# A change to a kernel

A Trainium2 kernel in raw Bass. Each change is traced through the code before it is run; then its result is given, and at the end why.

## The inputs

From the reference program:

~~~python
D_MODEL = 1024
BATCH = 1
SEQ = 256
DEPTH = 2
DEC_BATCH = 8
DEC_SEQ = 4
PAST_LEN = 1024
PAGE_SIZE = 128
HEAD_DIM = 64
DIL_PAIRS = ((128, 1), (512, 4), (2048, 16))
N_DIL = len(DIL_PAIRS)
H_A = D_MODEL // 2 // HEAD_DIM
H_B = D_MODEL // 2 // HEAD_DIM
H_BKV = 2
G_B = H_B // H_BKV
SWA_WINDOW = 128
H_R = 4
DK_R = D_MODEL // H_R
DV_R = 2 * DK_R
RET_CHUNK = 128
D_FF = 4 * D_MODEL
ROPE_THETA = 10000.0
BLOCK = 128
NORM_EPS = 1e-6
GN_EPS = 1e-5
NEG_INF = -1e30
N_EVEN = (DEPTH + 1) // 2
N_ODD = DEPTH // 2
A_COLS = N_DIL * 3 * H_A * HEAD_DIM
B_Q = H_B * HEAD_DIM
B_KV = H_BKV * HEAD_DIM
MIX_IN = A_COLS + B_Q + 2 * B_KV
MIX_OUT = (H_A + H_B) * HEAD_DIM
RET_QK = H_R * DK_R
RET_V = H_R * DV_R
RET_IN = 2 * RET_QK + 2 * RET_V
kernel_name = 'hybrid_dilated_swa_retention_decoder_step'
_drawn_inputs = setup_inputs
def setup_inputs(seed: int = 0) -> dict:
    key = jax.random.key(seed)
    ks = jax.random.split(key, 15)
    def nrm(k, shape, scale):
        return jax.random.normal(k, shape, jnp.float32) * scale
    return {
        'x_prompt': nrm(ks[0], (BATCH, SEQ, D_MODEL), 1.0),
        'x_sample': nrm(ks[1], (DEC_BATCH, DEC_SEQ, D_MODEL), 1.0),
        'cache_dil_w128': nrm(ks[2], (N_EVEN, DEC_BATCH, min(DIL_PAIRS[0][0], PAST_LEN), 2, H_A, HEAD_DIM), 1.0),
        'cache_dil_w512': nrm(ks[3], (N_EVEN, DEC_BATCH, min(DIL_PAIRS[1][0], PAST_LEN), 2, H_A, HEAD_DIM), 1.0),
        'cache_dil_w2048': nrm(ks[4], (N_EVEN, DEC_BATCH, min(DIL_PAIRS[2][0], PAST_LEN), 2, H_A, HEAD_DIM), 1.0),
        'cache_swa': nrm(ks[5], (N_EVEN, DEC_BATCH, min(SWA_WINDOW, PAST_LEN), 2, H_BKV, HEAD_DIM), 1.0),
        'state_ret': nrm(ks[6], (N_ODD, DEC_BATCH, H_R, DK_R, DV_R), 0.5),
        'norm_gains': 1.0 + nrm(ks[7], (DEPTH, 4, D_MODEL), 0.05),
        'w_in_mix': nrm(ks[8], (N_EVEN, D_MODEL, MIX_IN), D_MODEL ** -0.5),
        'w_out_mix': nrm(ks[9], (N_EVEN, MIX_OUT, D_MODEL), MIX_OUT ** -0.5),
        'attn_sinks': nrm(ks[10], (N_EVEN, H_B), 1.0),
        'w_in_ret': nrm(ks[11], (N_ODD, D_MODEL, RET_IN), D_MODEL ** -0.5),
        'w_out_ret': nrm(ks[12], (N_ODD, RET_V, D_MODEL), RET_V ** -0.5),
        'w_ff1': nrm(ks[13], (DEPTH, D_MODEL, D_FF), D_MODEL ** -0.5),
        'w_ff2': nrm(ks[14], (DEPTH, D_FF, D_MODEL), D_FF ** -0.5),
    }
def setup_inputs(seed=0):
    import zlib
    import numpy as np
    out = dict(_drawn_inputs(seed))
    spreads = {}
    factors = {}
    for name, (base, spread) in spreads.items():
        noise = np.random.default_rng([zlib.crc32(name.encode()), seed]).standard_normal(out[name].shape)
        drawn = base * np.exp(spread * noise) if base else spread * noise
        out[name] = __import__('jax').numpy.asarray(drawn.astype(out[name].dtype))
    for name, factor in factors.items():
        out[name] = (out[name] * factor).astype(out[name].dtype)
    return out
~~~

## The kernel

This version passes the check below. Parts that the changes do not touch are left out, as marked.

~~~python
from contextlib import ExitStack
import numpy as np
import concourse.bass as bass
from concourse import mybir
F32 = mybir.dt.float32
F32R = mybir.dt.float32r
ALU = mybir.AluOpType
ACT = mybir.ActivationFunctionType
ds = bass.ds
P = 128
D = 1024
KT = D // P
SEQ = 256
NB, NT = 8, 4
NS = NB * NT
T = SEQ + NS
PAST = 1024
HD = 64
HALF = HD // 2
NH = 8
NG = 3
DILS = (1, 4, 16)
WINS = (128, 512, 2048)
NBR = NG + 1
NHR, DK, DV = 4, 256, 512
# ... lines 26 to 34 left out
NEG = -1e30
SCALE = HD ** -0.5
# ... lines 37 to 45 left out
KSLOTS = 2
N_CUNIT = 16
N_Q, N_KV, N_BKV, N_MIXOUT, N_FF, N_RETIN, N_RETOUT = 8, 12, 1, 4, 16, 24, 8
# ... lines 49 to 59 left out
Q_ORDER = (1, 2, 0, 3)
# ... lines 61 to 69 stand in the diff
RET_ORDER = (_head_strips(0) + _head_strips(1) + (16, 17) + _head_strips(2) + (18, 19) + _head_strips(3)
# ... lines 71 to 84 left out
N_RUN_ROWS = 4
N_RUN_OUT = 11
HALF_COUNT = (1, 3, 4, 6)
C_GAIN = 0
C_SINKP = C_GAIN + 64
# ... lines 90 to 94 left out
N_COL = C_HEAD + 4
GAMMA = [1.0 - 2.0 ** (-5.0 - h) for h in range(NHR)]
def build_program(nc, wst, x_in, cols, trig, mats, pmask, dmask, rmask, qkdec, kcache, vcache, state,
                  x_out, k_out, v_out, pstate_out, sstate_out):
    with ExitStack() as ctx:
        def sem(name):
            return ctx.enter_context(nc.semaphore(name))
        def sb(name, shape, dt=F32, scope=ctx):
            return scope.enter_context(nc.sbuf_tensor(name, shape, dt))
# ... lines 104 to 109 left out
        hH_rows = sb("hH", [P, KT, T + ROW_PAD], F32R)
        hL_rows = sb("hL", [P, KT, T + ROW_PAD], F32R)
        hH, hL = hH_rows[:, :, 0:T], hL_rows[:, :, 0:T]
        y = sb("y", [P, KT, T])
        sqacc = sb("sqacc", [P, 4, T])
        sq, acc = sqacc[:, 0:2, :], sqacc[:, 2:4, :]
        norms = sb("norms", [P, 4, T])
# ... lines 117 to 119 left out
        trigs = sb("trigs", [P, 4, T])
        trig_sb, trigR = trigs[:, 0:2, :], trigs[:, 2:4, :]
        col = sb("col", [P, N_COL])
        scratch = sb("scratch", [P, 1])
        mat = sb("mat", [P, 7, P])
        NVT = 4 * NG + 1
        with ExitStack() as mix:
            qT = sb("qT", [P, 4 * NBR, T], F32, mix)
            kT = sb("kT", [P, 4 * NBR, T], F32, mix)
            vtok = sb("vtok", [P, 2, NVT * P], F32, mix)
            vnew = tmp[:, :, :].rearrange("p a t -> p (a t)")[:, 0:NH * HD]
            pm = sb("pm", [P, NBR, 2 * P], F32, mix)
            dm = sb("dm", [P, CW], F32, mix)
# ... lines 133 to 139 stand in the diff
            sp_sb = y[:, :, :].rearrange("p k t -> p (k t)").rearrange("p (g c) -> p g c", g=NG_D)
# ... lines 141 to 151 stand in the diff
                at = (vtok_flat[:, 512 * i:512 * i + 512] if i < 6
                      else (tmp if i == 6 else norms[:, 0:2, :]).rearrange("p a t -> p (a t)")[:, 0:512])
# ... lines 154 to 196 left out
        banks = ctx.enter_context(nc.psum_tensor("banks", [P, 8, 512], F32))
        def G(j):
            return banks[:, 2 * (j % 2):2 * (j % 2) + 2, 0:T]
        def pair(u):
# ... lines 201 to 203 left out
        def both(a):
            return a.unsqueeze(1).broadcast_to([P, 2, T])
        ident, mean_d, mean_v = mat[:, 0, :], mat[:, 1, :], mat[:, 2, :]
# ... lines 207 to 225 stand in the diff
            p = at - S_RETIN
# ... lines 227 to 233 stand in the diff
        def gain(layer, norm, k):
            c = C_GAIN + (4 * layer + norm) * KT + k
            return col[:, c:c + 1]
        cols_in, mats_in, x_landed, trig_in, mask_in, rmask_in = map(
            sem, ("cols_in", "mats_in", "x_landed", "trig_in", "mask_in", "rmask_in"))
        w_landed = [sem(f"w_landed{i}") for i in range(RAWS)]
        h_round, l_split, strip_used = map(sem, ("h_round", "l_split", "strip_used"))
        g_dve, y_copied, g_act = map(sem, ("g_dve", "y_copied", "g_act"))
        hx_round, hx_split = map(sem, ("hx_round", "hx_split"))
        sq_sum, ms_done, rms_done, rs_done = map(sem, ("sq_sum", "ms_done", "rms_done", "rs_done"))
        t_done, x_done = map(sem, ("t_done", "x_done"))
# ... lines 245 to 250 stand in the diff
        o_round, o_split, q_zero, q_spread = map(sem, ("o_round", "o_split", "q_zero", "q_spread"))
        c_landed = [sem(f"c_landed{i}") for i in range(10)]
        pick_round, pick_split = sem("pick_round"), sem("pick_split")
        c_used, v_new, d_newmasked, v_stored2 = map(sem, ("c_used", "v_new", "d_newmasked", "v_stored2"))
        d_newT, d_newcopied, d_newrow, d_masked, d_max, d_max2, d_negmax, d_exp, d_l, d_norm, d_pturned, d_ptcopied = map(
            sem, ("d_newT", "d_newcopied", "d_newrow", "d_masked", "d_max", "d_max2", "d_negmax", "d_exp", "d_l",
                  "d_norm", "d_pturned", "d_ptcopied"))
        d_ocopA, d_ocopB, d_oturned = map(sem, ("d_ocopA", "d_ocopB", "d_oturned"))
# ... lines 259 to 262 left out
        mix_round, mix_split = sem("mix_round"), sem("mix_split")
        d_valcopied = sem("d_valcopied")
# ... lines 265 to 279 left out
        block = ctx.enter_context(nc.Block())
# ... lines 281 to 298 left out
        def _(sp):
# ... lines 300 to 312 left out
            def key_load(k):
                hf, g, j = k // 8, k // CL % NG_D, k % CL
                sp.dma_start(cslot(k), kcache[4 * g:4 * g + 4, j, :, CPART * hf:CPART * hf + CPART].rearrange("n p k -> p n k")
                             ).then_inc(c_landed[C_AT[k]], 16)
# ... lines 317 to 329 left out
            for s in range(RAWS, S_MIXOUT):
                sp.wait_ge(l_split, s - RAWS + 1)
                sp.dma_start(raw[:, s % RAWS, :], wst[MIX_ORDER[s]]).then_inc(w_landed[s % RAWS], 16)
                if s == RAWS:
                    sp.dma_start(dm[:, :], dmask[:, 0:CW]).then_inc(mask_in, 16)
                if s == RAWS + 1:
                    sp.wait_ge(trigR_done, 1)
# ... lines 337 to 345 stand in the diff
            sp.wait_ge(l_split, 20)
            value_load(0)
            for k in (1, 2):
                sp.wait_ge(c_used, 12 + k)
# ... lines 350 to 411 left out
        def _(pool):
# ... lines 413 to 417 left out
            for i, br in enumerate(Q_ORDER):
                pool.wait_ge(rope_out, 1 + 2 * (2 * i + 2))
                for s in range(2):
                    for h in range(4):
                        r = slice(32 * h, 32 * h + 32)
                        nc.gpsimd.tensor_copy(
                            qz(br, s)[r].rearrange("p z (n s t h) -> p z n s t h", n=NB, s=2, t=NT)[:, :, :, s, :, h],
                            qT[r, 4 * br + 2 * s:4 * br + 2 * s + 2, SEQ:T].rearrange(
                                "p z (n t) -> p z n t", t=NT)).then_inc(q_spread, 1)
            pool.wait_ge(g_dve, GBUF + USER[18] + 1)
            pool.dma_start(v_out[:, 0:8, :], vT[:, 0:8, :]).then_inc(v_stored, 16)
# ... lines 429 to 435 stand in the diff
            nc.gpsimd.memset(kpad[:, :, :, :], 0.0).then_inc(r_zero, 1)
# ... lines 437 to 452 left out
        def _(pe):
# ... lines 454 to 467 left out
            def run(n):
                for _ in range(n):
                    nc.tensor.matmul(banks[:, 2, 0:T], wL[:, S_MIXOUT % 2, 0:P], wL[:, S_MIXOUT % 2, 0:T], start=True, stop=True)
# ... lines 471 to 597 left out
            def turn_new():
                pe.wait_ge(d_newcopied, 1)
                for g in range(NG_D):
                    mm = nc.tensor.transpose(banks[:, 7, 256 + g * P:256 + g * P + P], nt_sb[:, g * P:g * P + P], ident)
                mm.then_inc(d_newrow, 1)
            def turn_v(i, bank):
# ... lines 604 to 610 stand in the diff
                    for i in ii:
                        if i == 6 and c:
                            continue
# ... lines 614 to 617 left out
            for p in range(S_MIXOUT):
# ... lines 619 to 631 left out
                if p == 15:
# ... lines 633 to 701 stand in the diff
                if g:
                    pe.wait_ge(d_ptcopied, 3 * g)
                for i in range(NKT + 1):
                    at = (i * P if i < NKT - 1 else CD + 96 if i == NKT - 1 else CD)
                    w = P if i < NKT else 96
                    bank = (1, 7, 0)[i // 4]
                    mm = nc.tensor.transpose(banks[0:w, bank, i % 4 * P:i % 4 * P + P], sp_sb[:, g, at:at + w], ident)
                at = SROW - NS
                mm = nc.tensor.matmul(banks[96:P, 0, 0:P], sp_sb[:, g, at:at + NS], ident, start=True, stop=True)
# ... lines 711 to 717 stand in the diff
                    mm = nc.tensor.matmul(out[32 * q:32 * q + 32, :], st_sb[:, g, CD + 32 * q:CD + 32 * q + 32],
                                          cslot(N_CUNIT + k)[:, q, :].rearrange("p (k f d) -> p k f d", k=2, f=4)[:, :, 0, :],
                                          start=False, stop=True, skip_group_check=True)
                mm.then_inc(c_used, 1)
            def new_values(g):
                nc.tensor.matmul(banks[:, 7, :], st_sb[0:96, g, CW:SROW], vnew[0:96, :], start=True, stop=False,
                                 skip_group_check=True)
            def cached_values(k):
                g, i, n = k // 8, V_PART[k % 8], N_CUNIT + k
                pe.wait_ge(c_landed[C_AT[n]], 16 * (C_AT[:n].count(C_AT[n]) + 1))
                for q in range(4):
                    mm = nc.tensor.matmul(banks[32 * q:32 * q + 32, 7, :], st_sb[:, g, i * P + 32 * q:i * P + 32 * q + 32],
                                          cslot(n)[:, q, :], start=False, stop=i == NKT - 2, skip_group_check=True)
                mm.then_inc(c_used, 1)
            def turn_o(g):
                pe.wait_ge(d_ocopA, g + 1)
                pe.wait_ge(d_ocopB, g + 1)
                if g:
                    pe.wait_ge(pick_split, 8 * g)
# ... lines 737 to 743 stand in the diff
            pe.wait_ge(v_tok, 4)
            scores(0)
            pe.wait_ge(g_dve, GBUF + USER[20] + 1)
# ... lines 747 to 753 stand in the diff
            pe.wait_ge(v_tok, 7)
            pe.wait_ge(v_new, 2)
# ... lines 756 to 793 stand in the diff
                    turn_o(0)
# ... lines 795 to 801 stand in the diff
                    pe.wait_ge(g_act, j - 1)
                product(S_MIXOUT + j, S_MIXOUT + j, G(j), hH, hL, half=j == N_MIXOUT - 1)
# ... lines 804 to 1012 left out
        def _(act):
# ... lines 1014 to 1131 left out
            nc.scalar.activation(vnew[0:96, :], banks[0:96, 7, :], ACT.Copy).then_inc(v_new, 1)
            copy_v(6, 0)
# ... lines 1134 to 1159 stand in the diff
                nc.scalar.activation(st_sb[:, g, 0:512], banks[:, 1, :], ACT.Copy).then_inc(d_ptcopied, 1)
                if g == 0:
                    nc.scalar.activation(st_sb[:, g, 512:CW], banks[:, 7, :], ACT.Copy).then_inc(d_ptcopied, 1)
            def round_mix(half):
                if half == 0:
                    arrived, loads = landed(S_MIXOUT)
                    act.wait_ge(arrived, 16 * loads)
                    act.wait_ge(c_used, N_CUNIT + 6)
                c = slice(half * HALF_STRIP, half * HALF_STRIP + HALF_STRIP)
                nc.scalar.activation(wH[:, S_MIXOUT % 2, c], raw[:, S_MIXOUT % RAWS, c],
# ... lines 1170 to 1176 stand in the diff
            def pick_act(g, pairs):
                act.wait_ge(d_oturned, g + 1)
                for hp in pairs:
# ... lines 1180 to 1212 stand in the diff
                if j == 0:
# ... lines 1214 to 1335 left out
        def _(dve):
# ... lines 1337 to 1471 left out
            nc.vector.tensor_tensor(trigR[:, :, :], trig_sb[:, :, :], both(rs_pre[:, :]), ALU.mult).then_inc(trigR_done, 1)
            dve.wait_ge(trigR_done, 1)
            def rope(p, rj, to, t0):
                rotate(p, USER[p], USER[p], rj, lambda z: to[:, t0 + z:t0 + z + 1, :], p if p >= 2 else None,
                       mix_bank(USER[p]))
# ... lines 1477 to 1482 stand in the diff
                for g in range(NG_D):
                    new, newm = banks[:, 7, 256 + g * P:256 + g * P + P], dm_new[:, g * P:g * P + P]
                    for a, (c, w) in enumerate(((slice(CD, CD + 96), slice(0, 96)), (slice(SROW - NS, SROW), slice(96, P)))):
                        nc.vector.tensor_tensor_reduce(out=sp_sb[:, g, c], in0=new[:, w], in1=newm[:, w], scale=1.0,
                                                       scalar=-3e38, op0=ALU.add, op1=ALU.max,
                                                       accum_out=dsm[:, g, 2 + a:3 + a]).then_inc(d_newmasked, 1)
            def old_masks(g):
# ... lines 1490 to 1494 left out
                sm = dsm[:, g, :]
# ... lines 1496 to 1528 left out
            for i in range(6):
                p = P_V + i
                dve.wait_ge(strip_used, p + 1)
# ... lines 1532 to 1537 stand in the diff
                    old_masks(0)
                if p == 18:
                    decode_norm(0)
                if p == 19:
# ... lines 1542 to 1591 stand in the diff
                nc.vector.tensor_copy(st_sb[:, g, 512:CW], banks[:, 7, :]).then_inc(d_valcopied, 1)
            def copy_o_samples(g):
# ... lines 1594 to 1600 stand in the diff
                c = slice(half * HALF_STRIP, half * HALF_STRIP + HALF_STRIP)
                nc.vector.tensor_tensor(wL[:, S_MIXOUT % 2, c], raw[:, S_MIXOUT % RAWS, c],
                                        wH[:, S_MIXOUT % 2, c].bitcast(F32),
                                        ALU.subtract).then_inc(l_split if half else mix_split, 1)
            def pick_dve(g, pairs):
                dve.wait_ge(pick_round, 8 * g + 2 * (pairs[-1] + 1))
                for hp in pairs:
                    for e in range(2):
# ... lines 1609 to 1632 stand in the diff
            residual(0, S_FF1A - 1, 1, 0, 2)
# ... lines 1634 to 1835 left out
    for half in (HALF, DK // 2):
# ... lines 1837 to 1844 left out
    rows = [(diff >= 0) & (diff <= w) & (diff % dil == 0) for w, dil in zip(WINS, DILS)]
    rows.append((diff >= 0) & (diff <= 127))
    pm = np.where(np.stack(rows, axis=1), 0.0, NEG).astype(np.float32)
# ... lines 1848 to 1864 left out
    sm = np.where(okk, g ** np.maximum(ti % 4 - pp % 4, 0), 0.0) / 16
# ... lines 1866 to 1872 left out
    col = np.zeros((P, N_COL), np.float32)
# ... lines 1874 to 1880 left out
    for tb in range(2):
# ... lines 1882 to 1907 left out
    pm, dm, rm, dec = _masks()
# ... lines 1909 to 1929 left out
    rows = []
# ... lines 1931 to 1937 left out
~~~

## The check

Each version is built for the chip and then run in the instruction-level simulator with its race detector on. The run must end, and the outputs must be finite and agree with the reference within bounds. A version can fail by a data race, a semaphore race, a deadlock, NaN or inf, wrong values, a read of memory that it has not written, or a refusal by the build. The simulator fills memory that was never written with NaN and refuses most reads of bytes that still belong to an earlier tile. The race detector takes semaphore waits and drains, with what follows from them, as order. Queue order serves between TensorE's matmuls and transposes, except in the row-tile case below; on another engine it does not order a compute instruction's write after an earlier compute instruction's read, whatever the distance. It also counts as data races, when nothing orders them, two engines on one PSUM bank and 32-partition quadrant, reads included; two matmuls from different row tiles of one tiling mode into one bank and quadrant; and two Pool instructions in which different Q7 cores both read or both write the same 16 partitions, the cores being counted from each operand's start partition. A wait on an engine's compute instruction covers its earlier compute instructions. Most reads of SBUF or PSUM bytes last written under another tensor's name are refused, padding included.

## Change 1, to the kernel above

~~~diff
--- before.py
+++ after.py
@@ -61,9 +61,14 @@
 MIX_ORDER = (2, 3, 4, 5, 0, 1, 6, 7, 20, 8, 9, 12, 13, 16, 17, 10, 11, 14, 15, 18, 19)
 P_BKV, P_K, P_V = 8, 9, 15
 USER = tuple(range(10)) + (11,) + tuple(range(13, 23))
-K_AT = tuple(range(3, 15)) + (18, 18, 19, 19)
+K_AT = (4, 4, 6, 6, 8, 8, 10, 10, 12, 12, 14, 14, 18, 18, 19, 19)
 C_AT = 7 * (8, 9) + (1, 2) + (3, 8, 9, 0, 5, 7, 1, 2, 4, 6, 3, 8, 9, 0, 4, 6)
 V_STEP = ((), (1, 2), (3, 4), (5, 6, 7), (), (9, 10, 11), (12, 13, 14), (15,), ())
+TILES = (((1, 0), (0, 0), (2, 0), (0, 1)), ((0, 0), (1, 1), (0, 1), (2, 1)))
+MASK_AT = (2, 1)
+N_STEP = 4
+N_A = 4 * N_STEP
+N_PAIR = 2 * N_STEP
 V_PART = (NKT - 1,) + tuple(range(NKT - 1))
 def _head_strips(h):
     return 4 + h, h, 8 + 2 * h, 9 + 2 * h
@@ -133,7 +138,9 @@
             dm_new = trig_sb[:, 0, 0:NG_D * P]
             cache_sb = sb("cache_sb", [P, KSLOTS, 4 * CPART], F32, mix)
             vT = sb("vT", [P, NVT, T], F32, mix)
-            small = sb("small", [P, 4, 10], F32, mix)
+            small = sb("small", [P, 64], F32, mix)
+            small_b = small[:, 0:32].rearrange("p (a c) -> p a c", a=4)
+            small_a = small[:, 32:64].rearrange("p (a c) -> p a c", a=8)
             ob_sb = dm[:, :].rearrange("p (g c) -> p g c", g=NG_D)
             dsm = tmp[:, :, :].rearrange("p a t -> p (a t)")[:, 512:512 + 20 * NG_D].rearrange("p (g c) -> p g c", g=NG_D)
             nt_sb = acc.rearrange("p a t -> p (a t)")[:, 0:NG_D * P]
@@ -141,11 +148,15 @@
             st_sb = sp_sb
             kz = y[:, 0, :]
             vT_flat = vT[:, :, :].rearrange("p a t -> p (a t)")
-            PW = 9 * P
-            p_bufs = [vT_flat[:, 0:PW], vT_flat[:, PW:2 * PW], sqacc[:, :, :].rearrange("p a t -> p (a t)"),
-                      norms[:, :, :].rearrange("p a t -> p (a t)")]
-            pt_bufs = [a.rearrange("p (b c) -> p b c", b=3)
-                       for a in (vT_flat[:, 2 * PW:3 * PW], trigs[:, :, :].rearrange("p a t -> p (a t)"))]
+            PA, PW = 9 * P, 4 * P
+            p_bufs = [a[:, i * PW:i * PW + PW]
+                      for a in (vT_flat[:, 0:PA], vT_flat[:, PA:2 * PA], sqacc[:, :, :].rearrange("p a t -> p (a t)"),
+                                norms[:, :, :].rearrange("p a t -> p (a t)")) for i in range(2)]
+            pt_bufs = [a[:, i * PW:i * PW + PW]
+                       for a in (vT_flat[:, 2 * PA:3 * PA], trigs[:, :, :].rearrange("p a t -> p (a t)")) for i in range(2)]
+            pm_flat = pm[:, :, :].rearrange("p a c -> p (a c)")
+            def parity(a):
+                return a.rearrange("p (i b) -> p b i", b=2)
             vtok_flat = vtok[:, :, :].rearrange("p a t -> p (a t)")
             def qz(br, s):
                 i = 2 * br + s
@@ -207,19 +218,21 @@
         MS = banks[:, 7, 0:T]
         MSC, TOKENS = banks[:, 7, 0:3], (0, P, T - P)
         eps, gn_eps = col[:, C_EPS:C_EPS + 1], col[:, C_GNEPS:C_GNEPS + 1]
-        S26 = banks[:, 2:7, :].rearrange("p a c -> p (a c)")
         def late(u):
-            if u >= NH:
-                return banks[:, 2 + u % 2, 0:256]
-            return S26[:, 0:768] if u % 2 == 0 else S26[:, 1792:2560]
+            return banks[:, 2 + u % 2, 0:256]
         def early(u):
-            if u >= NH:
-                return banks[:, 2 + u % 2, 256:384]
-            return S26[:, 768:1152] if u % 2 == 0 else S26[:, 1408:1792]
-        def rounds(u):
-            return 3 * (u + 1) if u < NH else 3 * NH + u - NH + 1
-        def o_bank(p):
-            return banks[:, 4, P:P + SEQ]
+            return banks[:, 2 + u % 2, 256:384]
+        def units(p):
+            return range(4 * p, 4 * p + 4) if p < N_STEP else range(N_A + 2 * (p - N_STEP), N_A + 2 * (p - N_STEP) + 2)
+        def pairs_of(p):
+            return (2 * p, 2 * p + 1) if p < N_STEP else (N_PAIR + p - N_STEP,)
+        def o_part(p):
+            return banks[:, 6, p % 3 * P:p % 3 * P + P] if p < N_PAIR else banks[:, 6, 0:SEQ]
+        def o_rows(to, p):
+            if p < N_PAIR:
+                return parity(to[:, 2 * (p // 4) + p % 2, 0:SEQ])[:, p // 2 % 2, :]
+            return to[:, 4 + p - N_PAIR, 0:SEQ]
+        WINDOW = banks[:, 6, 3 * P:4 * P]
         def out_y(j):
             return banks[:, OUT_BANK[j]:OUT_BANK[j] + 2, 0:T]
         def raw_slot(at):
@@ -227,7 +240,7 @@
             return 1 + (p - RET_RAW) % 3 if RET_RAW <= p < N_RETIN else at % RAWS
         def own_head(g, hp, e):
             r = slice(64 * e, 64 * e + 64)
-            src = banks[r, 5:7, hp * P:hp * P + P].rearrange("p m (n s t h) -> p m n s t h", n=4, s=2, t=NT)
+            src = banks[r, 4:6, hp * P:hp * P + P].rearrange("p m (n s t h) -> p m n s t h", n=4, s=2, t=NT)
             return (lambda dst: dst[r, :, SEQ + 16 * g:SEQ + 16 * g + 16].rearrange(
                         "p (m k) (n t) -> p m k n t", m=2, t=NT)[:, :, hp, :, :],
                     src[:, :, :, hp // 2, :, 2 * (hp % 2) + e])
@@ -245,6 +258,7 @@
         rope_mul, rope_out, trigR_done, kz_done, sel_done = map(
             sem, ("rope_mul", "rope_out", "trigR_done", "kz_done", "sel_done"))
         v_turned, v_tok, k_stored, v_stored = map(sem, ("v_turned", "v_tok", "k_stored", "v_stored"))
+        mask_made = sem("mask_made")
         scored, masked, max_scaled, negmax, exp_done, l_done, p_norm, p_turned, pt_copied, pv_done = map(sem, (
             "scored", "masked", "max_scaled", "negmax", "exp_done", "l_done", "p_norm", "p_turned", "pt_copied",
             "pv_done"))
@@ -337,9 +351,10 @@
                     sp.dma_start(dm_new[:, :], dmask[:, CW:CW + NG_D * P]).then_inc(mask_in, 16)
                 if s == RAWS + 2:
                     sp.dma_start(pm[:, :, :], pmask).then_inc(mask_in, 16)
-                if K_AT[0] + 5 <= s <= K_AT[11] + 5:
-                    sp.wait_ge(c_used, s - 6 - KSLOTS + 1)
-                    key_load(s - 6)
+                for k in range(KSLOTS, 14):
+                    if K_AT[k - KSLOTS] + 5 == s:
+                        sp.wait_ge(c_used, k - KSLOTS + 1)
+                        key_load(k)
             for s in (17, 18):
                 sp.wait_ge(l_split, s + 1)
                 key_load(s - 3)
@@ -429,7 +444,7 @@
             pool.wait_ge(g_dve, GBUF + USER[20] + 1)
             pool.dma_start(v_out[:, 8:NVT, :], vT[:, 8:NVT, :]).then_inc(v_stored2, 16)
             pool.wait_ge(rope_out, 1 + 2 * 4 * NBR)
-            pool.wait_ge(pv_done, NH)
+            pool.wait_ge(pv_done, N_PAIR + 4)
             pool.dma_start(k_out, kT[:, :, :]).then_inc(k_stored, 16)
             pool.wait_ge(strip_used, S_RETIN)
             nc.gpsimd.memset(vpad[:, :, :, :], 0.0).then_inc(r_zero, 1)
@@ -604,7 +619,8 @@
                 for c in range(2 if i < 6 else 1):
                     for tb in range(2):
                         at = tb * 256 + c * P
-                        mm = nc.tensor.transpose(banks[:, bank, at:at + P], vT[:, 2 * i + c, tb * P:tb * P + P], ident)
+                        rows = vT[:, 2 * i + c, tb * P:tb * P + P] if i == 6 else parity(vT[:, 2 * i + c, 0:SEQ])[:, tb, :]
+                        mm = nc.tensor.transpose(banks[:, bank, at:at + P], rows, ident)
                 mm.then_inc(v_turned, 1)
             def turn_new_v(ii):
                 for c in range(2):
@@ -633,69 +649,62 @@
                     new_scores()
                 if p == 16:
                     turn_new()
-            def branches(u):
-                return list(range(NG)) if u < NH else [NG]
-            def score(u, br, out, qq, kk, z):
-                j = u % NH
-                r = slice(32 * (j % 4), 32 * (j % 4) + 32)
-                t = (2 * br + j // 4) * 2 + z
-                return nc.tensor.matmul(out, qT[r, t, qq], kT[r, t, kk], start=z == 0, stop=z == 1)
-            def scores(p):
-                pair = (2 * p, 2 * p + 1)
-                if p:
-                    pe.wait_ge(masked, 4 * p)
-                if p == 0:
+            def scores(w):
+                if w:
+                    pe.wait_ge(masked, 4 * w)
+                else:
                     pe.wait_ge(d_masked, 2 * NG_D)
-                for a, br in enumerate(branches(2 * p)):
+                quad, block = w // 2, w % 2
+                for a, (br, keys) in enumerate(TILES[block]):
                     for z in range(2):
-                        for u in pair:
-                            score(u, br, late(u)[:, a * 256:a * 256 + 256], slice(P, 2 * P), slice(0, 2 * P), z)
-                for a, br in enumerate(branches(2 * p)):
-                    if a == 2 and p >= 2:
-                        pe.wait_ge(o_split, p - 1)
+                        t = (2 * br + quad) * 2 + z
+                        for i in range(4):
+                            r = slice(32 * i, 32 * i + 32)
+                            mm = nc.tensor.matmul(banks[:, 2 + i, a * P:a * P + P], parity(qT[r, t, 0:SEQ])[:, block, :],
+                                                  parity(kT[r, t, 0:SEQ])[:, keys, :], start=z == 0, stop=z == 1)
+                            if (a, z) == (3, 1):
+                                mm.then_inc(scored, 1)
+            def window_scores(p):
+                pe.wait_ge(masked, N_A + 4 * p)
+                for out, qq, kk in ((late, slice(P, 2 * P), slice(0, 2 * P)), (early, slice(0, P), slice(0, P))):
                     for z in range(2):
-                        for u in pair:
-                            if p < 4 and u % 2 and a == 0:
-                                continue
-                            mm = score(u, br, early(u)[:, a * P:a * P + P], slice(0, P), slice(0, P), z)
-                            if z and a == len(branches(u)) - 1 and (u % 2 == 0 or p >= 4):
+                        for u in (2 * p, 2 * p + 1):
+                            r = slice(32 * (u % 4), 32 * (u % 4) + 32)
+                            t = (2 * NG + u // 4) * 2 + z
+                            mm = nc.tensor.matmul(out(u), qT[r, t, qq], kT[r, t, kk], start=z == 0, stop=z == 1)
+                            if z and out is early:
                                 mm.then_inc(scored, 1)
-            def last_scores(p):
-                pe.wait_ge(scored, 2 * p + 1)
-                for z in range(2):
-                    mm = score(2 * p + 1, 0, early(2 * p + 1)[:, 0:P], slice(0, P), slice(0, P), z)
-                mm.then_inc(scored, 1)
-            def turn_p(u, a):
-                n = len(branches(u))
-                i = rounds(u) - n + a
-                if a == 0:
-                    pe.wait_ge(p_norm, 2 * (u + 1))
-                if i >= 2:
-                    pe.wait_ge(pt_copied, i - 1)
-                bank = i % 2
-                if i == 1:
-                    pe.wait_ge(d_ocopB, 1)
-                if u == NH + 1:
-                    pe.wait_ge(d_ocopB, 2)
-                for c, at in enumerate((n * 256 + a * P, a * 256, a * 256 + P)):
-                    mm = nc.tensor.transpose(banks[:, bank, c * P:c * P + P], p_bufs[u % 4][:, at:at + P], ident)
+            def turn_p(u):
+                pe.wait_ge(p_norm, u + 1 if u < N_A else N_A + 2 * (u - N_A + 1))
+                if u < 2:
+                    pe.wait_ge(d_ptcopied, 3 + u + 1)
+                else:
+                    pe.wait_ge(pt_copied, u - 1)
+                for c, at in enumerate((0, P, 2 * P, 3 * P) if u < N_A else (2 * P, 0, P)):
+                    mm = nc.tensor.transpose(banks[:, u % 2, c * P:c * P + P], p_bufs[u % 8][:, at:at + P], ident)
                 mm.then_inc(p_turned, 1)
             def pv(p):
-                pe.wait_ge(pt_copied, rounds(2 * p + 1))
-                if p:
+                pe.wait_ge(pt_copied, 2 * (p + 1))
+                if p == N_PAIR:
+                    pe.wait_ge(o_split, N_PAIR)
+                elif p > N_PAIR:
                     pe.wait_ge(o_split, p)
-                if p < 3:
-                    pe.wait_ge(masked, 4 * (p + 2))
-                br_ = branches(2 * p)
-                for a, br in enumerate(br_):
+                elif p >= 3:
+                    pe.wait_ge(o_split, p - 2)
+                if p < N_PAIR:
+                    for a, (br, keys) in enumerate(TILES[p // 2 % 2]):
+                        for e in range(2):
+                            v0 = 4 * br * P + (4 * (p // 4) + 2 * (p % 2) + e) * HD
+                            mm = nc.tensor.matmul(o_part(p)[64 * e:64 * e + 64, :], vtok[:, keys, v0:v0 + HD],
+                                                  pt_bufs[2 * (p % 2) + e][:, a * P:a * P + P], start=a == 0, stop=a == 3)
+                else:
                     for half in range(2):
                         for e in range(2):
-                            j = (2 * p + e) % NH
-                            v0 = 4 * br * P + (j * HD if br < NG else j // 4 * HD)
+                            v0 = 4 * NG * P + (p - N_PAIR) // 2 * HD
                             c = slice(0, 2 * P) if half == 0 else slice(P, 2 * P)
-                            mm = nc.tensor.matmul(o_bank(p)[64 * e:64 * e + 64, c], vtok[:, half, v0:v0 + HD],
-                                                  pt_bufs[e][:, a, 0:2 * P] if half == 0 else pt_bufs[e][:, a, 2 * P:3 * P],
-                                                  start=a == 0 and half == 0, stop=a == len(br_) - 1 and half == 1)
+                            at = pt_bufs[2 * (p % 2) + e][:, 0:2 * P] if half == 0 else pt_bufs[2 * (p % 2) + e][:, 2 * P:3 * P]
+                            mm = nc.tensor.matmul(o_part(p)[64 * e:64 * e + 64, c], vtok[:, half, v0:v0 + HD], at,
+                                                  start=half == 0, stop=half == 1)
                 mm.then_inc(pv_done, 1)
             def turn_d(g):
                 pe.wait_ge(d_norm, 2 * g + 2)
@@ -711,7 +720,11 @@
                 mm.then_inc(d_pturned, 1)
             def window_values(g):
                 k = 8 * g
-                out = banks[:, 1, 3 * P:4 * P]
+                out = WINDOW
+                if g:
+                    pe.wait_ge(d_ocopB, g)
+                else:
+                    pe.wait_ge(d_ptcopied, 3)
                 nc.tensor.matmul(out, st_sb[96:P, g, CW:SROW], vnew[96:P, 0:P], start=True, stop=False, skip_group_check=True)
                 pe.wait_ge(c_landed[C_AT[N_CUNIT + k]], 16 * (C_AT[:N_CUNIT + k].count(C_AT[N_CUNIT + k]) + 1))
                 for q in range(4):
@@ -737,7 +750,7 @@
                 for m in range(2):
                     for hp in range(4):
                         at = (sp_sb if m == 0 else ob_sb)[:, g, hp * P:hp * P + P]
-                        mm = nc.tensor.transpose(banks[:, 5 + m, hp * P:hp * P + P], at, ident)
+                        mm = nc.tensor.transpose(banks[:, 4 + m, hp * P:hp * P + P], at, ident)
                 mm.then_inc(d_oturned, 1)
             pe.wait_ge(d_masked, 2 * NG_D)
             turn_new_v(range(4))
@@ -747,7 +760,6 @@
             turn_v(4, 0)
             turn_v(5, 1)
             turn_new_v((4, 5)).then_inc(v_turned, 1)
-            last_scores(0)
             pe.wait_ge(v_tok, 5)
             turn_v(6, 0)
             turn_new_v((6,)).then_inc(v_turned, 1)
@@ -756,38 +768,32 @@
             turn_d(0)
             scores(1)
             turn_d(1)
-            last_scores(1)
+            window_values(0)
             for p in range(1, NH + 1):
                 ahead = list(V_STEP[p])
-                if 1 < p < NH:
+                if 1 < p < N_STEP:
                     scores(p)
-                for e in range(2):
-                    u = 2 * (p - 1) + e
-                    for a in range(len(branches(u))):
-                        if u == 0 and a == 0:
-                            pe.wait_ge(d_ptcopied, 3 + 1)
-                        turn_p(u, a)
-                        if u == 0 and a == 0:
-                            pe.wait_ge(d_ptcopied, 3 + 2)
-                            window_values(0)
-                            pe.wait_ge(d_valcopied, 1)
-                            new_values(0)
-                        if 1 < p < 4 and e == 0 and a == 0:
-                            last_scores(p)
-                        if ahead and a == 1:
-                            cached_values(ahead.pop(0))
-                    if ahead and p > 4:
+                if N_STEP <= p < NH:
+                    window_scores(p - N_STEP)
+                for e, u in enumerate(units(p - 1)):
+                    turn_p(u)
+                    if u == 0:
+                        pe.wait_ge(d_valcopied, 1)
+                        new_values(0)
+                    if ahead and e % 2:
                         cached_values(ahead.pop(0))
-                    if p == NH:
-                        pe.wait_ge(p_norm, 4 * NH)
-                        pe.wait_ge(mix_split, 1)
-                        run(N_RUN_ROWS)
-                pv(p - 1)
+                    if ahead and p > N_STEP and not e:
+                        cached_values(ahead.pop(0))
+                if p == NH:
+                    pe.wait_ge(mix_split, 1)
+                    run(N_RUN_ROWS)
+                for i in pairs_of(p - 1):
+                    pv(i)
+                    if ahead:
+                        cached_values(ahead.pop(0))
                 if p == NH:
                     run(N_RUN_OUT)
-                for k in ahead:
-                    cached_values(k)
-                if p == 4:
+                if p == N_STEP:
                     pe.wait_ge(d_ocopA, 1)
                     new_values(1)
                     window_values(1)
@@ -795,7 +801,7 @@
                 if p == 7:
                     turn_o(1)
             pe.wait_ge(pick_split, 8 * NG_D)
-            pe.wait_ge(o_split, NH)
+            pe.wait_ge(o_split, N_PAIR + 4)
             pe.wait_ge(mix_split, 1)
             for j in range(N_MIXOUT):
                 if j >= 2:
@@ -1134,26 +1140,27 @@
             act.wait_ge(v_turned, 9)
             nc.scalar.activation(vnew[96:P, 0:P], banks[96:P, 7, 0:P], ACT.Copy).then_inc(v_new, 1)
             def exps(u):
-                n = 3 if u < NH else 1
                 act.wait_ge(negmax, u + 1)
-                sm, p = small[:, u % 4, :], p_bufs[u % 4]
-                for b, c in ((0, slice(0, n * 256)), (1, slice(n * 256, n * 384))):
+                p = p_bufs[u % 8]
+                if u < N_A:
+                    sm = small_a[:, u % 8, :]
+                    nc.scalar.activation(p, p, ACT.Exp, bias=sm[:, 1:2], scale=SCALE,
+                                         accum_out=sm[:, 2:3]).then_inc(exp_done, 1)
+                    return
+                sm = small_b[:, u % 4, :]
+                for b, c in ((0, slice(0, 256)), (1, slice(256, 384))):
                     nc.scalar.activation(p[:, c], p[:, c], ACT.Exp, bias=sm[:, 2 + b:3 + b],
                                          scale=SCALE, accum_out=sm[:, 4 + b:5 + b]).then_inc(exp_done, 1)
-                if u >= NH:
-                    nc.scalar.activation(sm[:, 6:8], sm[:, 2:4], ACT.Exp,
-                                         bias=col[:, C_SINKP + u:C_SINKP + u + 1]).then_inc(exp_done, 1)
+                sink = C_SINKP + NH + u - N_A
+                nc.scalar.activation(sm[:, 6:8], sm[:, 2:4], ACT.Exp, bias=col[:, sink:sink + 1]).then_inc(exp_done, 1)
             def copy_pt(u):
-                n = 3 if u < NH else 1
-                for a in range(n):
-                    i = rounds(u) - n + a
-                    act.wait_ge(p_turned, i + 1)
-                    if a == 0 and u >= 2:
-                        act.wait_ge(pv_done, u // 2)
-                    if u == 0 and a == 0:
-                        act.wait_ge(v_stored2, 16)
-                    nc.scalar.activation(pt_bufs[u % 2][:, a, :], banks[:, i % 2, 0:384],
-                                         ACT.Copy).then_inc(pt_copied, 1)
+                act.wait_ge(p_turned, u + 1)
+                if u == 0:
+                    act.wait_ge(v_stored2, 16)
+                if u >= 4:
+                    act.wait_ge(pv_done, (u - 4) // 2 + 1)
+                n = 4 * P if u < N_A else 3 * P
+                nc.scalar.activation(pt_bufs[u % 4][:, 0:n], banks[:, u % 2, 0:n], ACT.Copy).then_inc(pt_copied, 1)
             def copy_st(g):
                 act.wait_ge(d_pturned, g + 1)
                 nc.scalar.activation(st_sb[:, g, CW:SROW], banks[:, 0, 0:P], ACT.Copy).then_inc(d_ptcopied, 1)
@@ -1170,7 +1177,7 @@
                                      ACT.Copy).then_inc(h_round if half else mix_round, 1)
             def round_o(p):
                 act.wait_ge(pv_done, p + 1)
-                nc.scalar.activation(hH[:, p, 0:SEQ], o_bank(p), ACT.Copy).then_inc(o_round, 1)
+                nc.scalar.activation(o_rows(hH, p), o_part(p), ACT.Copy).then_inc(o_round, 1)
             def copy_o_samples(g):
                 act.wait_ge(c_used, N_CUNIT + 8 * (g + 1))
                 nc.scalar.activation(sp_sb[:, g, 0:512], banks[:, 7, :], ACT.Copy).then_inc(d_ocopA, 1)
@@ -1180,33 +1187,44 @@
                     for e in range(2):
                         dst, src = own_head(g, hp, e)
                         nc.scalar.activation(dst(hH), src, ACT.Copy).then_inc(pick_round, 1)
-            for p in range(NH + 1):
-                if p == 0:
-                    copy_st(0)
-                else:
-                    if p == 4:
-                        copy_o_samples(0)
-                    if p in (5, 6):
-                        pick_act(0, range(2 * (p - 5), 2 * (p - 5) + 2))
-                    copy_pt(2 * (p - 1))
-                    if p in (5, 6):
-                        round_mix(p - 5)
-                    if p == 7:
-                        copy_o_samples(1)
-                    if p == NH:
-                        pick_act(1, range(2))
-                    copy_pt(2 * p - 1)
-                    if p == NH:
-                        act.wait_ge(pick_split, 12)
-                        pick_act(1, range(2, 4))
+            copy_st(0)
+            for u in units(0):
+                exps(u)
+            copy_st(1)
+            for p in range(1, NH + 1):
+                now, before = units(p) if p < NH else (), units(p - 1)
+                if p < N_STEP:
+                    for e in range(4):
+                        copy_pt(before[e])
+                        if e:
+                            exps(now[e - 1])
+                    exps(now[3])
+                    for i in pairs_of(p - 1):
+                        round_o(i)
+                    continue
+                if p == N_STEP:
+                    copy_o_samples(0)
+                    for u in before[0:2]:
+                        copy_pt(u)
+                if p in (5, 6):
+                    pick_act(0, range(2 * (p - 5), 2 * (p - 5) + 2))
+                copy_pt(before[-2])
+                if p in (5, 6):
+                    round_mix(p - 5)
+                if p == 7:
+                    copy_o_samples(1)
+                if p == NH:
+                    pick_act(1, range(2))
+                copy_pt(before[-1])
+                if p == NH:
+                    act.wait_ge(pick_split, 12)
+                    pick_act(1, range(2, 4))
                 if p < NH:
-                    exps(2 * p)
-                if p:
-                    round_o(p - 1)
+                    exps(now[0])
+                for i in pairs_of(p - 1):
+                    round_o(i)
                 if p < NH:
-                    exps(2 * p + 1)
-                if p == 0:
-                    copy_st(1)
+                    exps(now[1])
             act.wait_ge(c_used, N_CUNIT + 16)
             round_strip(S_MIXOUT + 1, S_MIXOUT + 1)
             for j in range(N_MIXOUT):
@@ -1477,6 +1495,21 @@
             def spread_rope(s):
                 dve.wait_ge(sel_done, s + 1)
                 rotate(None, 10 + 2 * s, 10 + 2 * s, 9 + 2 * s, lambda z: kT[:, 12 + 2 * s + z:13 + 2 * s + z, :])
+            def tile_of(t, c=0, n=P):
+                return pm_flat[:, t * P + c:t * P + c + n]
+            def parity_masks():
+                dve.wait_ge(mask_in, 48)
+                for to, of, c in ((2, 3, P - 2), (4, 5, P - 8)):
+                    nc.vector.tensor_tensor(tile_of(to, 0, c), tile_of(of, 0, c), tile_of(of, P - c, c), ALU.max).then_inc(mask_made, 1)
+                    nc.vector.tensor_copy(tile_of(to, c, P - c), tile_of(of, c, P - c)).then_inc(mask_made, 1)
+                dve.wait_ge(mask_made, 4)
+                nc.vector.tensor_tensor(tile_of(3), tile_of(1), tile_of(0, 64), ALU.min).then_inc(mask_made, 1)
+                nc.vector.tensor_tensor(tile_of(5, 0, P - 1), tile_of(1, 1, P - 1), tile_of(0, 64, P - 1), ALU.min).then_inc(mask_made, 1)
+                nc.vector.memset(tile_of(5, P - 1, 1), NEG).then_inc(mask_made, 1)
+                dve.wait_ge(mask_made, 7)
+                nc.vector.tensor_tensor(tile_of(0), tile_of(1), tile_of(0, 63), ALU.min).then_inc(mask_made, 1)
+                dve.wait_ge(mask_made, 8)
+                nc.vector.tensor_copy(tile_of(1), tile_of(0)).then_inc(mask_made, 1)
             def new_masks():
                 dve.wait_ge(d_newrow, 1)
                 dve.wait_ge(mask_in, 48)
@@ -1532,6 +1565,8 @@
                 nc.vector.tensor_tensor(vT[:, 2 * i:2 * i + 2, :], G(USER[p]), both(rs_pre[:, :]), ALU.mult).then_inc(g_dve, 1)
                 if p + SPL < S_MIXOUT:
                     split_strip(p + SPL, p + SPL)
+                if p == 15:
+                    parity_masks()
                 if p == 16:
                     new_masks()
                 if p == 17:
@@ -1542,50 +1577,55 @@
                     old_masks(1)
             decode_norm(1)
             def mask_unit(u):
-                n = 3 if u < NH else 1
-                br = slice(0, 3) if u < NH else slice(3, 4)
-                pair, odd = u // 2, u % 2
-                if u >= 4:
-                    dve.wait_ge(p_turned, rounds(u - 4))
+                p = p_bufs[u % 8]
                 if u == 0:
                     dve.wait_ge(v_stored, 16)
+                    dve.wait_ge(mask_made, 9)
+                if u >= 8:
+                    dve.wait_ge(p_turned, u - 8 + 1)
                 dve.wait_ge(scored, u + 1)
-                sm, p = small[:, u % 4, :], p_bufs[u % 4]
-                nc.vector.tensor_tensor_reduce(
-                    out=p[:, 0:n * 256], in0=late(u)[:, 0:n * 256], in1=pm[:, br, :].rearrange("p a c -> p (a c)"),
-                    scale=1.0, scalar=-3e38, op0=ALU.add, op1=ALU.max, accum_out=sm[:, 0:1]).then_inc(masked, 1)
-                if u < NH and not odd:
-                    dve.wait_ge(scored, 2 * pair + 2)
-                nc.vector.tensor_tensor_reduce(
-                    out=p[:, n * 256:n * 384].rearrange("p (a c) -> p a c", a=n),
-                    in0=early(u)[:, 0:n * P].rearrange("p (a c) -> p a c", a=n), in1=pm[:, br, P:2 * P],
-                    scale=1.0, scalar=-3e38, op0=ALU.add, op1=ALU.max, accum_out=sm[:, 1:2]).then_inc(masked, 1)
-                dve.wait_ge(masked, 2 * (u + 1))
-                if u < NH:
-                    nc.vector.tensor_scalar(sm[:, 2:4], sm[:, 0:2], -SCALE, None, ALU.mult).then_inc(negmax, 1)
+                if u < N_A:
+                    sm, at = small_a[:, u % 8, :], MASK_AT[u // 4 % 2] * P
+                    nc.vector.tensor_tensor_reduce(
+                        out=p, in0=banks[:, 2 + u % 4, :], in1=pm_flat[:, at:at + PW],
+                        scale=1.0, scalar=-3e38, op0=ALU.add, op1=ALU.max, accum_out=sm[:, 0:1]).then_inc(masked, 1)
+                    dve.wait_ge(masked, u + 1)
+                    nc.vector.tensor_scalar(sm[:, 1:2], sm[:, 0:1], -SCALE, None, ALU.mult).then_inc(negmax, 1)
                     return
-                nc.vector.tensor_scalar(sm[:, 8:10], sm[:, 0:2], SCALE, col[:, C_SINKP + u:C_SINKP + u + 1],
+                b = u - N_A
+                sm = small_b[:, u % 4, :]
+                for e, (c, at, keys) in enumerate(((slice(0, 256), late(u), pm[:, NG, :]),
+                                                   (slice(256, 384), early(u), pm[:, NG, P:2 * P]))):
+                    nc.vector.tensor_tensor_reduce(
+                        out=p[:, c], in0=at, in1=keys, scale=1.0, scalar=-3e38, op0=ALU.add, op1=ALU.max,
+                        accum_out=sm[:, e:e + 1]).then_inc(masked, 1)
+                dve.wait_ge(masked, N_A + 2 * (b + 1))
+                sink = C_SINKP + NH + b
+                nc.vector.tensor_scalar(sm[:, 0:2], sm[:, 0:2], SCALE, col[:, sink:sink + 1],
                                         ALU.mult, ALU.max).then_inc(max_scaled, 1)
-                dve.wait_ge(max_scaled, u - NH + 1)
-                nc.vector.tensor_scalar(sm[:, 2:4], sm[:, 8:10], -1.0, None, ALU.mult).then_inc(negmax, 1)
+                dve.wait_ge(max_scaled, b + 1)
+                nc.vector.tensor_scalar(sm[:, 2:4], sm[:, 0:2], -1.0, None, ALU.mult).then_inc(negmax, 1)
             def norm_unit(u):
-                n = 3 if u < NH else 1
-                sm, p = small[:, u % 4, :], p_bufs[u % 4]
-                if u < NH:
-                    dve.wait_ge(exp_done, 2 * (u + 1))
-                    nc.vector.reciprocal(sm[:, 8:10], sm[:, 4:6]).then_inc(l_done, 1)
+                p = p_bufs[u % 8]
+                if u < N_A:
+                    sm = small_a[:, u % 8, :]
+                    dve.wait_ge(exp_done, u + 1)
+                    nc.vector.reciprocal(sm[:, 3:4], sm[:, 2:3]).then_inc(l_done, 1)
                     dve.wait_ge(l_done, u + 1)
-                else:
-                    dve.wait_ge(exp_done, 2 * NH + 3 * (u - NH + 1))
-                    nc.vector.tensor_tensor(sm[:, 0:2], sm[:, 4:6], sm[:, 6:8], ALU.add).then_inc(l_done, 1)
-                    dve.wait_ge(l_done, NH + 2 * (u - NH) + 1)
-                    nc.vector.reciprocal(sm[:, 8:10], sm[:, 0:2]).then_inc(l_done, 1)
-                    dve.wait_ge(l_done, NH + 2 * (u - NH) + 2)
-                for b, c in ((0, slice(0, n * 256)), (1, slice(n * 256, n * 384))):
-                    nc.vector.tensor_scalar(p[:, c], p[:, c], sm[:, 8 + b:9 + b], None, ALU.mult).then_inc(p_norm, 1)
+                    nc.vector.tensor_scalar(p, p, sm[:, 3:4], None, ALU.mult).then_inc(p_norm, 1)
+                    return
+                b = u - N_A
+                sm = small_b[:, u % 4, :]
+                dve.wait_ge(exp_done, N_A + 3 * (b + 1))
+                nc.vector.tensor_tensor(sm[:, 0:2], sm[:, 4:6], sm[:, 6:8], ALU.add).then_inc(l_done, 1)
+                dve.wait_ge(l_done, N_A + 2 * b + 1)
+                nc.vector.reciprocal(sm[:, 2:4], sm[:, 0:2]).then_inc(l_done, 1)
+                dve.wait_ge(l_done, N_A + 2 * b + 2)
+                for e, c in ((0, slice(0, 256)), (1, slice(256, 384))):
+                    nc.vector.tensor_scalar(p[:, c], p[:, c], sm[:, 2 + e:3 + e], None, ALU.mult).then_inc(p_norm, 1)
             def split_o(p):
                 dve.wait_ge(o_round, p + 1)
-                nc.vector.tensor_tensor(hL[:, p, 0:SEQ], o_bank(p), hH[:, p, 0:SEQ].bitcast(F32),
+                nc.vector.tensor_tensor(o_rows(hL, p), o_part(p), o_rows(hH, p).bitcast(F32),
                                         ALU.subtract).then_inc(o_split, 1)
             def copy_st(g):
                 dve.wait_ge(d_pturned, g + 1)
@@ -1594,7 +1634,7 @@
                 dve.wait_ge(c_used, N_CUNIT + 8 * g + 1)
                 nc.vector.tensor_copy(
                     ob_sb[:, g, :].rearrange("p (k f d) -> p k f d", k=2, f=4),
-                    banks[:, 1, 3 * P:4 * P].rearrange("p (k d) -> p k d", k=2).unsqueeze(2).broadcast_to([P, 2, 4, HD])
+                    WINDOW.rearrange("p (k d) -> p k d", k=2).unsqueeze(2).broadcast_to([P, 2, 4, HD])
                 ).then_inc(d_ocopB, 1)
             def split_mix(half):
                 dve.wait_ge(h_round if half else mix_round, S_MIXOUT + 1 if half else 1)
@@ -1609,24 +1649,28 @@
                         dst, src = own_head(g, hp, e)
                         nc.vector.tensor_tensor(dst(hL), src, dst(hH).bitcast(F32), ALU.subtract).then_inc(pick_split, 1)
             for p in range(NH):
+                now = units(p)
                 if p == 5:
                     copy_o_samples(1)
-                for e in range(2):
-                    mask_unit(2 * p + e)
+                for u in now:
+                    mask_unit(u)
                 if p in (5, 7):
                     split_mix(0 if p == 5 else 1)
                 if p == 6:
                     pick_dve(0, range(4))
-                norm_unit(2 * p)
+                norm_unit(now[0])
                 if p == 0:
                     copy_st(1)
                     copy_o_samples(0)
-                else:
-                    split_o(p - 1)
-                norm_unit(2 * p + 1)
+                for u in now[1:-1]:
+                    norm_unit(u)
+                if p:
+                    for i in pairs_of(p - 1):
+                        split_o(i)
+                norm_unit(now[-1])
             pick_dve(1, range(2))
             pick_dve(1, range(2, 4))
-            split_o(NH - 1)
+            split_o(N_PAIR + 3)
             split_strip(S_MIXOUT + 1, S_MIXOUT + 1)
             for j in range(N_MIXOUT):
                 down(0, S_MIXOUT + j, j, j == N_MIXOUT - 1, 0)
~~~

### Trace

1. Hunks in order:
   - `K_AT` is regrouped in pairs. `TILES`, `MASK_AT`, `N_STEP`=4, `N_A`=16 and `N_PAIR`=8 are new.
   - `small` becomes 64 floats, viewed as `small_b` (4x8) and `small_a` (8x4).
   - `p_bufs` becomes 8 pieces of 512 floats, `pt_bufs` 4 pieces; `parity` view added.
   - The dilated scores move to banks 2 to 5. `o_part` lies in bank 6 at `p % 3 * P`, and `WINDOW` is bank 6 columns 384:512. `own_head`/`turn_o` move to banks 4 and 5.
   - `mask_made` is new. The SP key loads follow the new `K_AT`. The `k_out` wait becomes 12.
   - `turn_v` transposes by parity. `scores`, `window_scores`, `turn_p`, `pv` and `window_values` are rewritten, and so is the PE loop.
   - ACT `exps`, `copy_pt`, `round_o` and its loop; DVE `parity_masks`, `mask_unit`, `norm_unit`, `split_o`, the WINDOW copy and its loop.

2. Key loads. `K_AT[k-2]+5 == s` gives keys 2,3 at s=9, keys 4,5 at s=11, and keys 12,13 at s=19. The old key k was loaded at s=k+6 and used at step k+3, a distance of 3. The new distance is also 3 (key 2: s=9, step 6), and key 12 has s=19 against step 18, as key 13 had. No key is used earlier than before. The PE lines that walk `K_AT` are left out. No cycle appears in the printed lines.

3. Masks. A column c of branch 0 means diff = 128+p-c.
   - Tile 2 is the OR (max) of tile 3 at x and x+2, so p-x is even and ≥0. Tile 4 is the OR at x and x+8, a multiple of 8. Both are right for dilations 4 and 16 at one parity.
   - Tile 3 is tile 1 AND column x+64: 0..64, same parity. Tile 5 is 1..64, even query with odd key, and its last column is NEG.
   - Tile 0 uses x+63: 0..63, odd query with even key, copied to tile 1.
   - `MASK_AT` 2 reads tiles 2,3,4,5 for `(1,0),(0,0),(2,0),(0,1)`. `MASK_AT` 1 reads 1,2,3,4 for `(0,0),(1,1),(0,1),(2,1)`. All eight match.
   - Writes after reads: waits at 4, 7 and 8 separate them. Tile 0's output overlaps its own source at 63 higher, read ahead of the write in ascending order. The Trainium skill gives fp32 `tensor_tensor` only the 1x mode. `mask_in` 48 covers the three mask DMAs. Closed.

4. Values. `parity(vT[...])[:, tb, :]` makes `vtok[:, tb]` parity tb for tiles 0 to 11, and tile 12 stays plain. `vtok[:, keys, v0:v0+HD]` with v0=4*br*P plus the head agrees, and the window pass uses tile 12.

5. Scores. In `scores`, row tile i writes only bank 2+i, so no two row tiles share a bank there. `scores(1)` waits `masked` 4 and `window_scores(0)` waits 16; `window_scores(1)` waits 20, two per window unit. The window units of a pair go to banks 2 and 3. Did anything hold banks 2 to 5 before `scores(0)`? It waits `d_masked` 4, which follows the DVE read of G(21) in banks 2 and 3, and `pe.wait_ge(v_tok, 4)` stands before it for ACT's copies of the turned values from banks 2 to 5. Closed.

6. Buffers. Unit 8 overwrites `p_bufs[0]` after `p_turned` 1; unit 23 reuses `p_bufs[7]` after `p_turned` 16. Unit 4's copy waits `pv_done` 1 and unit 6's waits 2, matching `pt_bufs[u % 4]`. vT pieces 0 to 3 end at 2048, inside the 2304 floats that `v_stored` covers. `pt_bufs[0]` starts at 2304, under `v_stored2`.

7. Can the start hang? PE runs turn_d(0), scores(1), turn_d(1), window_values(0). DVE masks 0 to 3 and ACT does copy_st(0), exps 0 to 3, copy_st(1). `scores(1)` needs `masked` 4, available from scores(0). turn_d(1) needs `d_ptcopied` 3, from copy_st(0). DVE's norm(0), copy_st(1), copy_o_samples(0) then have inputs. In loop 1 ACT runs copy 0, copy 1, exps 4, copy 2, exps 5, copy 3, exps 6, exps 7, round_o(0), round_o(1), each fed by units already masked. No cycle.

8. Bank 6, first use. `WINDOW` is written by window_values(0), and DVE reads it in copy_o_samples(0) before norm_unit(1). turn_p(1) waits `p_norm` 2, so pv(0) is behind that read. Closed for g=0.

9. Bank 6, pv(0) and pv(1). pv(0) writes columns 0:128, pv(1) columns 128:256, partitions 0:128 both. ACT's round_o(0) is `act.wait_ge(pv_done, p + 1)`, so 1, and reads bank 6. Does pv(1) wait for that read? Its only wait is `pe.wait_ge(pt_copied, 2 * (p + 1))`=4. The `elif p >= 3` wait does not apply. copy_pt(3) stands before round_o(0) on ACT, so `pt_copied` 4 says nothing of the read. Nor does `pv_done` 1 put the read after pv(1). The two accesses share bank 6 in all quadrants with no order. The Trainium skill's PSUM page names the unit of conflict as bank and quadrant, disjoint columns included.

10. Same place on ACT and DVE. ACT issues round_o(0) then round_o(1), and the second waits only `pv_done` 2. DVE's split_o(0) waits `o_round` 1 and reads `o_part(0)` in bank 6. Does anything order split_o(0) against round_o(1)? round_o(1) has no DVE wait after negmax 8, and split_o(0) needs only round_o(0). Both read bank 6, quadrants 0 to 3: a pair the check counts. It recurs for later pairs: round_o(3) waits only `pv_done` 4 and split_o(2) only `o_round` 3.

11. Remaining bank 6 places. pv(3) waits `o_split` 1, but turn_p(7)'s `p_norm` 8 already covers splits 0 and 1; pv(3) still meets round_o(2) unordered. After loop 4, window_values(1) waits `d_ocopA` 1 and `d_ocopB` 1 and writes bank 6 while round_o(6) and round_o(7) may read it. pv(8) waits `o_split` 8, which DVE reaches in step 4, before copy_o_samples(1) reads `WINDOW` in step 5; that pair is open too.

12. Value order. V_STEP 3 gives pops at e=1, e=3 and after pv(4); V_STEP 5 at e=0, e=1 and after pv(8). All are consumed in order, so the `c_used` counts hold.

13. Weighing. Masks, parity values, buffers and startup waits close. The three-slot rotation in bank 6 protects bytes but not the bank. Steps 9 and 10 are missing orders on every schedule, first met at pairs 0 and 1, before any output is compared. The forecast is a data race on PSUM bank 6 between pv(1), round_o and split_o.

Verdict before the run: it fails with a data race (chance of passing: 4 in 100).

### Result

The version failed with a data race.

~~~text
PsumBankConflict: PSUM bank conflict (core 0): Activation READ(banks) and the earlier PE WRITE(banks) both use PSUM bank 6, partitions 0-31, and nothing orders them: the earlier instruction is PE instruction #1341 and engine Activation is only synchronized with PE instructions through #1334.
Prior Instruction I-1934 :  PE Matmult out=[dt.float32@banks_set+3200:[[4096, 64], [1, 128]]] in=[dt.float32@trigs_set+384:[[1152, 128], [1, 128]], dt.float32@vtok_set+1792:[[3328, 128], [1, 64]]] start_tensor_calc=False stop_tensor_calc=True tile_size=(128, 64) tile_position=(0, 0) 
Current Instruction I-6659 : ACT Activation wait:S[pv_done]>=1 out=[dt.float32r@hH_set:[[2336, 128], [2, 128]]] in=[dt.float32@banks_set+3072:[[4096, 128], [1, 128]], 0, 1, 0] func=ActivationFunctionType.Copy  update:S[o_round]++1
~~~

## Trying a fix

Step 9 found this pair, and steps 10 and 11 its siblings. PE #1341 is the last matmul of `pv(1)` (`banks_set+3200` is bank 6, column 128). The reader at column 0 is `round_o(0)`, synchronized through #1334, hence `pv_done` 1. A full bank order is owed, including both `WINDOW` handovers.

~~~diff
--- before.py
+++ after.py
@@ -686,10 +686,8 @@
             def pv(p):
                 pe.wait_ge(pt_copied, 2 * (p + 1))
+                if p:
+                    pe.wait_ge(o_split, p)
                 if p == N_PAIR:
-                    pe.wait_ge(o_split, N_PAIR)
-                elif p > N_PAIR:
-                    pe.wait_ge(o_split, p)
-                elif p >= 3:
-                    pe.wait_ge(o_split, p - 2)
+                    pe.wait_ge(d_ocopB, NG_D)
                 if p < N_PAIR:
                     for a, (br, keys) in enumerate(TILES[p // 2 % 2]):
@@ -724,4 +722,5 @@
                 if g:
                     pe.wait_ge(d_ocopB, g)
+                    pe.wait_ge(o_split, N_PAIR)
                 else:
                     pe.wait_ge(d_ptcopied, 3)
~~~

Each `pv(p)` now follows `split_o(p - 1)`, which follows `round_o(p - 1)`, so no two engines meet in bank 6. `window_values(1)` follows `split_o(7)`, and `pv(8)` the second `WINDOW` copy. The new risk is a deadlock: `split_o(2p - 2)` stands behind masks, exps and norms of step p, but their scores are issued before `pv(2p - 2)`, so no cycle appears. Faults in later steps or left-out lines could still surface. Chance of passing: 82 in 100.

The patched version passed the check.

The run confirms that the full order in bank 6 ends the conflict without a deadlock; nothing was run on a chip. The patch cures the fault and keeps the parity masks, values and buffers. It gives up the overlap of pair outputs that `p % 3 * P` was meant to allow. No run tested the two `WINDOW` waits alone.

PE #1341 is not "the last matmul of `pv(1)`": it is the a=3, e=0 one, and e=1 follows.

## Why change 1 failed

The deciding rule is in the check's text and on the Trainium skill's PSUM page: two engines may not touch one PSUM bank and 32-partition quadrant unordered, even at other columns. In the passing kernel one `pv` per step filled `o_bank`, and the next waited `o_split` p.

That page reports `PSUM_COLLISION` measured for a TensorE write against a ScalarE read there, with colliding readers mostly getting wrong data, so on a chip an overlap can give wrong outputs (not run).

The trace in hindsight. The forecast before the first run was right, and step 9 decided it.

Step 6 is false in "vT pieces 0 to 3 end at 2048": the second pair starts at 1152, so they end at 2176, still inside 2304.

Steps 10 and 11 name further open pairs, which no run showed failing. The patched version orders them all: `pv(p)` waits `o_split` p, `window_values(1)` waits `o_split` 8, and `pv(8)` waits `d_ocopB` 2.

The passing run, which keeps the masks, parity values and buffers, settles those of steps 3, 4 and 6 for the simulator. Step 2 rested partly on PE lines left out.

To carry over. When a change splits one PSUM output into column slots of a single bank that is filled and drained in turn, check every two accesses by different engines, two reads included, that share the bank and a 32-partition quadrant, and not only those to the same slot.
